# A change to a kernel

A Trainium2 kernel in raw Bass. Each change is traced through the code before it is run; then its result is given, and at the end why.

## The inputs

From the reference program:

~~~python
D_MODEL = 1024
BATCH = 1
SEQ = 512
DEPTH = 1
DEC_BATCH = 8
DEC_SEQ = 16
PAST_LEN = 128
CHUNK = 64
D_CONV = D_MODEL
CONV_W = 3
RET_HEADS = 4
RET_DK = D_MODEL // RET_HEADS
RET_DV = D_MODEL // RET_HEADS
D_RET_V = RET_HEADS * RET_DV
D_MIX = D_MODEL
ROPE_BASE = 10000.0
PEER_HEADS = 8
N_KEYS = 128
N_EXPERTS = N_KEYS * N_KEYS
PEER_TOPK = 16
D_KEY = 256
D_HALF = D_KEY // 2
PEER_BLOCK = 128
EPS = 1e-6
IN_SPLITS = (D_CONV, D_CONV, D_CONV, RET_HEADS * RET_DK, RET_HEADS * RET_DK, D_RET_V, D_RET_V, D_MIX, D_MIX)
D_IN = 3 * D_CONV + 2 * RET_HEADS * RET_DK + 2 * D_RET_V + 2 * D_MIX
kernel_name = 'hybrid_conv_retention_peer_stream_step'
_drawn_inputs = setup_inputs
def setup_inputs(seed: int = 0) -> dict:
    key = jax.random.key(seed)
    ks = jax.random.split(key, 15)
    nrm = jax.random.normal
    f32 = jnp.float32
    return {
        'x_prompt': nrm(ks[0], (BATCH, SEQ, D_MODEL), f32),
        'x_sample': nrm(ks[1], (DEC_BATCH, DEC_SEQ, D_MODEL), f32),
        'state_conv': nrm(ks[2], (DEPTH, DEC_BATCH, CONV_W - 1, D_CONV), f32),
        'state_ret': nrm(ks[3], (DEPTH, DEC_BATCH, RET_HEADS, RET_DK, RET_DV), f32) * RET_DK ** -0.5,
        'norm1_g': 1.0 + 0.02 * nrm(ks[4], (DEPTH, D_MODEL), f32),
        'w_in': nrm(ks[5], (DEPTH, D_MODEL, D_IN), f32) * D_MODEL ** -0.5,
        'conv_w': nrm(ks[6], (DEPTH, CONV_W, D_CONV), f32) * CONV_W ** -0.5,
        'w_out': nrm(ks[7], (DEPTH, D_MIX, D_MODEL), f32) * D_MIX ** -0.5,
        'norm2_g': 1.0 + 0.02 * nrm(ks[8], (DEPTH, D_MODEL), f32),
        'peer_wq': nrm(ks[9], (DEPTH, D_MODEL, PEER_HEADS * D_KEY), f32) * D_MODEL ** -0.5,
        'peer_subkeys': nrm(ks[10], (DEPTH, 2, N_KEYS, D_HALF), f32) * D_HALF ** -0.5,
        'peer_u': nrm(ks[11], (DEPTH, N_EXPERTS, D_MODEL), f32) * D_MODEL ** -0.5,
        'peer_v': nrm(ks[12], (DEPTH, N_EXPERTS, D_MODEL), f32) * PEER_HEADS ** -0.5,
        'final_g': 1.0 + 0.02 * nrm(ks[13], (D_MODEL,), f32),
    }
def setup_inputs(seed=0):
    import zlib
    import numpy as np
    out = dict(_drawn_inputs(seed))
    spreads = {}
    factors = {}
    for name, (base, spread) in spreads.items():
        noise = np.random.default_rng([zlib.crc32(name.encode()), seed]).standard_normal(out[name].shape)
        drawn = base * np.exp(spread * noise) if base else spread * noise
        out[name] = __import__('jax').numpy.asarray(drawn.astype(out[name].dtype))
    for name, factor in factors.items():
        out[name] = (out[name] * factor).astype(out[name].dtype)
    return out
~~~

## The kernel

This version passes the check below. Parts that the changes do not touch are left out, as marked.

~~~python
from contextlib import ExitStack
import numpy as np
import concourse.bass as bass
from concourse import mybir
from concourse.alu_op_type import AluOpType as ALU
F32 = mybir.dt.float32
F32R = mybir.dt.float32r
BF16 = mybir.dt.bfloat16
U32 = mybir.dt.uint32
ACT = mybir.ActivationFunctionType
AX = mybir.AxisListType
ds = bass.ds
P = 128
D = 1024
KT = D // P
PROMPT, STREAMS, STEP = 512, 8, 16
T = PROMPT + STREAMS * STEP
TT = T // P
PT = PROMPT // P
HALF = T // 2
PAST = 128
CONV_W = 3
HEADS, DK, DV = 4, 256, 256
PH, NKEY, TOPK = 8, 128, 16
SIDES = 2 * PH
KW = 6
GROUP = 4
# ... lines 28 to 30 left out
A_MIX = 9 * KT
# ... lines 32 to 37 left out
LOWEST = -3.0e38
NS = 2
ND = TT - NS
SD = NS * P
TD = T - SD
NB = TD // GT
ROWS = NS * P
PAIR = 2
NPAIR = ROWS // PAIR
SLOTS = 14
UP_BANKS = 2
EXP_AT = (10, 23, 48, 74, 99)
SCORES_AT = {1: 11, 2: 24, 3: 58, 4: 84}
# ... lines 51 to 56 stand in the diff
NPAIR_U = 4 * GAP
def rows_order():
    order = [("u", r) for r in range(PAIR)]
# ... lines 60 to 105 left out
class Line:
    def __init__(self, eng, sem):
        self.eng, self.sem, self.base, self.n = eng, sem, 0, 0
    def turn(self, i, per):
        self.start, self.per = self.base + self.n, per
        self.base, self.n = self.start + i * per, 0
    def close(self, turns):
        assert self.n == self.per, (self.n, self.per)
        self.base, self.n = self.start + turns * self.per, 0
# ... lines 115 to 117 left out
    def then(self, ins):
        self.mark(ins)
        self.eng.wait_ge(self.sem, self.base + self.n)
# ... lines 121 to 127 stand in the diff
            return nc.alloc_sbuf_tensor_at(f"b{names[0]}", shape, dt, offset=off)
        def take(cursor, shape, dt):
            n = int(np.prod(shape[1:])) * (2 if dt == BF16 else 4)
            n = (n + 31) // 32 * 32
            t = at(cursor[0], shape, dt)
# ... lines 133 to 135 left out
        def sem(name):
            return ctx.enter_context(nc.semaphore(name))
        base = [(nc.sbuf_base + 63) // 64 * 64]
        h_from = base[0]
        h_hi = take(base, [P, KT, T], F32R)
        h_lo = take(base, [P, KT, T], F32R)
        x = take(base, [P, TT, D], F32)
        raw = take(base, [P, GROUP, D], F32)
        wa_from = base[0]
        wa_hi = [take(base, [P, D], F32R) for _ in range(GROUP)]
# ... lines 146 to 151 stand in the diff
        rms = take(base, [P, TT], F32)
        rstd = take(base, [P, TT], F32)
        eps = take(base, [P, 1], F32)
        nothing = take(base, [P, 1], F32)
        after = base[0]
        r = [after]
        yret = take(r, [P, KT, T], F32)
# ... lines 159 to 193 left out
        wb = [top - 8 * D * 4]
        assert c[0] <= wb[0]
        wb_hi, wb_lo = [], []
        for u in range(GROUP):
            wb_hi.append(take(wb, [P, D], F32R))
            wb_lo.append(take(wb, [P, D], F32R))
# ... lines 200 to 206 stand in the diff
        k1T = take(k, [P, TD], F32)
        k2T = take(k, [P, TD], F32)
        wT = take(k, [P, TD], F32)
        iotaK = take(k, [P, NKEY], F32)
        iota16 = take(k, [P, TOPK], F32)
        skT = take(k, [P, 2, NKEY], F32)
        row_id = take(k, [P, NS, PH * TOPK], U32)
        row_g = take(k, [P, NS, PH * TOPK], F32)
# ... lines 215 to 247 left out
        ps = ctx.enter_context(nc.psum_tensor("ps", [P, 8, 512], F32))
        gates = nc.dram_tensor("gates", [NB, P, NKEY, GT], F32).ap()
        acts = nc.dram_tensor("acts", [NKEY, P, TD], F32).ap()
# ... lines 251 to 258 left out
        peer_consts = sem("retrieval_consts_loaded")
        x_loaded = [sem(f"x_loaded{i}") for i in range(TT)]
# ... lines 261 to 264 left out
        xs_ready = sem("xs_ready")
# ... lines 266 to 307 left out
        gt_stored = [sem(f"gt_stored{i}") for i in range(2)]
        g_loaded = [sem(f"g_loaded{v}") for v in range(2)]
        al_loaded = [sem(f"al_loaded{v}") for v in range(2)]
# ... lines 311 to 316 stand in the diff
        row_done = sem("row_added")
        y_ready = sem("y_ready")
        y_stored = [sem(f"y_stored{i}") for i in range(2)]
        fin_loaded = sem("fin_loaded")
        N_W0 = A_MIX
        N_WQ = N_W0 + N_WOUT
        A_U = A_MIX + A_WQ
        A_V = A_U + NKEY
# ... lines 325 to 328 left out
        def _(sp):
            def tile_in(u, src, turn_, first=False):
                if not first:
                    sp.wait_ge(lo_ready, turn_ * GROUP + (u + 1 - GROUP))
# ... lines 333 to 338 stand in the diff
                tile_in(u, io["w_in"][u, :, :], 0, first=True)
            for t, n in ((cos, "cos"), (sin, "sin"), (g16, "g16"), (ones, "ones"), (g2, "norm2_g")):
                sp.dma_start(t[:, :], io[n]).then_inc(ret_consts, 16)
            sp.dma_start(kcol[:, :, :].rearrange("p a b -> p (a b)"), io["kcol"]).then_inc(ret_consts, 16)
            for u in range(GROUP):
                tile_in(u, io["w_in"][GROUP + u, :, :], 1)
            def state_of(name, h, s):
                return io[name][ds(h, 1), :, s, :, :].rearrange("o p a b -> (o p) a b")
            def states_out(g, which):
                for s in which:
                    sp.wait_ge(st_ready, g * (1 + STREAMS) + (s + 1))
                    if s == 0:
                        sp.dma_start(io["sp_out"][ds(g, 1), :, :, :].rearrange("o p a b -> (o p) (a b)"),
                                     sp_new[:, :]).then_inc(sp_stored, 16)
                    else:
                        sp.dma_start(state_of("ss_out", g, s - 1), s_in[:, s - 1, :, :]).then_inc(st_stored[s - 1], 16)
            STATES = {4: range(3), 5: range(3, 6), 6: range(6, 9)}
# ... lines 356 to 361 stand in the diff
                        for dst, n, w in ((dec, "dec", PROMPT), (dec_s, "dec_s", P), (gq, "gq", P)):
                            sp.dma_start(dst[:, :], io[n][:, ds(h * w - w, w)]).then_inc(tabs_loaded, 16)
                    if not first:
                        states_out(h - 2, STATES.get(t, ()))
                    if t == 7:
                        for s in range(STREAMS):
                            if not first:
                                sp.wait_ge(st_stored[s], h * 16 - 16)
                            sp.dma_start(s_in[:, s, :, :], state_of("s_in", h - 1, s)).then_inc(s_loaded[s], 16)
            head_in(1, True)
            with sp.Fori(2, HEADS + 1) as h:
                head_in(h, False)
# ... lines 374 to 386 stand in the diff
                else:
                    sp.wait_ge(a_used, A_MIX + i - 3)
                sp.dma_start(raw[:, i % GROUP, :], src).then_inc(loaded[i % GROUP], 16)
            def acts_out(e):
                sp.wait_ge(evac, A_U + e + 1)
                sp.dma_start(tile_of(acts, e), spill[:, e % 2, :]).then_inc(a_stored[e % 2], 16)
# ... lines 393 to 401 left out
            for i in range(2):
                sp.wait_ge(gt_stored[i], 16 * (NB // 2))
                sp.wait_ge(a_stored[i], 16 * (NKEY // 2))
            def group_in(g):
                if g >= 2:
                    sp.wait_ge(p_ready, (g - 1) * GROUP)
                src = gates[:, :, g * GROUP:(g + 1) * GROUP, :].rearrange("b p k t -> p b (k t)")
                sp.dma_start(gr[:, g % 2, :, :, :].rearrange("p b k t -> p b (k t)"), src).then_inc(g_loaded[g % 2], 16)
                src = acts[g * GROUP:(g + 1) * GROUP, :, :].rearrange("k p t -> p k t")
                sp.dma_start(al[:, g % 2, :, :], src).then_inc(al_loaded[g % 2], 16)
# ... lines 412 to 419 left out
            sp.wait_ge(row_done, ROWS)
            sp.dma_start(fin_g[:, :], io["final_g"]).then_inc(fin_loaded, 16)
            for tt in range(TT):
                sp.wait_ge(y_ready, tt + 1)
                sp.dma_start(io["y"][tt * P:(tt + 1) * P, :], fin_y[:, tt % 2, :]).then_inc(y_stored[tt % 2], 16)
            sp.wait_ge(y_stored[0], 16 * ((TT + 1) // 2))
            sp.wait_ge(y_stored[1], 16 * (TT // 2))
        @block.gpsimd
        def _(pool):
# ... lines 429 to 452 left out
                low(A, u, N_W0 + GROUP + u)
            for n, (kind, r_) in enumerate(ORDER):
# ... lines 455 to 466 stand in the diff
        def _(act):
            def high_a(u, n, a, ring_free=True):
# ... lines 469 to 479 left out
            def out_of_psum(dst, par, func, a):
                act.wait_ge(a_used, a + 1)
                nc.scalar.activation(two(dst), tile_psum(par), func).then_inc(evac, 1)
            def norm_row(which, tt):
# ... lines 484 to 488 left out
                nc.scalar.activation(rms[:, tt:tt + 1], ss[:, tt:tt + 1], ACT.Sqrt, bias=eps[:, 0:1],
                                     scale=1.0 / D).then_inc(rms_ready, 1)
            def scale_rows(which, tt, xs_):
# ... lines 492 to 494 left out
                nc.scalar.activation(xs_[:, tt % 2, :], x[:, tt, :], ACT.Copy,
                                     scale=rstd[:, tt:tt + 1]).then_inc(xs_ready, 1)
            act.dma_start(ident[:, :], io["ident"]).then_inc(consts, 16)
            act.dma_start(g1[:, :], io["norm1_g"]).then_inc(consts, 16)
            act.wait_ge(eps_ready, 1)
            for tt in range(TT):
                act.wait_ge(x_loaded[tt], 16)
# ... lines 502 to 507 left out
            def retention_step(g, t):
                if t in (1, 2):
                    for tt in range(4) if t == 1 else [4]:
                        act.wait_ge(kvT_done, g * TT + (tt + 1))
                        nc.scalar.activation(kv[:, tt, :], ps[:, 4 + tt % 4, :], ACT.Copy).then_inc(kv_ready, 1)
                if t == 4:
                    for et in range(2):
                        act.wait_ge(o_done, g * 2 + (et + 1))
                        nc.scalar.activation(o_sb[:, et, 0:PROMPT], ps[:, 6 - 2 * et, :], ACT.Copy).then_inc(o_ready, 1)
                if t == 7:
                    act.wait_ge(cross_done, g * STREAMS + STREAMS)
                    for et in range(2):
                        nc.scalar.activation(o_sb[:, et, PROMPT:T], ps[:, 7 - 2 * et, 0:P], ACT.Copy).then_inc(o_ready, 1)
# ... lines 521 to 523 left out
            def retention_end(g):
                act.wait_ge(st_ready, g * 9 + 9)
                act.wait_ge(ms_done, g + 1)
                nc.scalar.activation(two(sq[0]), ps[:, 5:8:2, 0:HALF], ACT.Sqrt, bias=eps[:, 0:1]).then_inc(orms_ready, 1)
            def head_tile(h, t, first=False, second=False):
# ... lines 529 to 536 left out
                if t < 4:
                    dst = qk_raw[:, t, :]
# ... lines 539 to 542 left out
                elif t < 6:
                    dst = vT[:, t - 4, :]
                else:
                    dst = yret[:, ds(h * 2 + (t - 6), 1), :].rearrange("p o t -> p (o t)")
                out_of_psum(dst, t % 2, ACT.Silu if t >= 6 else ACT.Copy, h * 8 + t)
            def gb_tile(t):
                a = HEADS * 8 + t
                high_a((t + 2) % GROUP, a + 2, a + 2)
                if t == 0:
                    retention_end(HEADS - 2)
                    act.wait_ge(qk_ready, 2 * HEADS)
# ... lines 554 to 567 left out
            def conv_tile(ct, u, first=False):
                if u == 0 and not first:
                    act.wait_ge(c_used, ct)
                out_of_psum(c_in[:, u, :], u % 2, ACT.Sigmoid if u == 3 else ACT.Copy, ct * GROUP + (HEADS * 8 + KT + u))
            def conv_tiles(ct, first=False):
                for u in range(GROUP):
                    a = ct * GROUP + (HEADS * 8 + KT + u)
                    high_a((u + 2) % GROUP, a + 2, a + 2)
                    if first and u == 0:
                        act.wait_ge(gate_used, KT)
                        act.dma_start(convw[:, :, :].rearrange("p a b -> p (a b)"), io["conv_w"]).then_inc(conv_consts, 16)
                        act.dma_start(sconv[:, :, :].rearrange("p a b -> p (a b)"), io["state_conv"]).then_inc(conv_consts, 16)
# ... lines 580 to 586 left out
            for s in [sp_stored] + st_stored:
                act.wait_ge(s, 16 * HEADS)
# ... lines 589 to 600 left out
            act.dma_start(io["newc"], newc[:, :, :].rearrange("p a b -> p (a b)")).then_inc(out_stored, 16)
            for tt in range(TT):
                act.wait_ge(acc_added, 2 * (tt + 1))
                norm_row(1, tt)
                if tt < TT - 1:
                    scale_rows(1, tt, xs2)
# ... lines 607 to 613 stand in the diff
            for s in range(SIDES):
                out_of_psum(qpT[:, s, :], s % 2, ACT.Copy, A_MIX + s)
            def up_evac(e):
# ... lines 617 to 619 left out
                nc.scalar.activation(spill[:, e % 2, :], ps[:, 2 + e % UP_BANKS, 0:TD], ACT.Gelu).then_inc(evac, 1)
# ... lines 621 to 626 left out
            def gate_out(n):
# ... lines 628 to 634 left out
                src = ps[:, 4 + n % 4, :].rearrange("p (t k) -> p k t", t=4)
                at_ = (n % 8) * 4
                nc.scalar.activation(gts[blk_ % 2][:, :, at_:at_ + 4], src, ACT.Copy).then_inc(gt_ready, 1)
# ... lines 638 to 656 left out
            for tt in range(TT):
                if tt < NS:
                    act.wait_ge(row_done, (tt + 1) * P)
                else:
                    act.wait_ge(acc_added, 10 + 2 * (tt - NS + 1))
                norm_row(2, tt)
        @block.vector
        def _(dve):
            line = Line(dve, dve_chain)
            def then(ins, s, value):
                ins.then_inc(s, 1)
                dve.wait_ge(s, value)
# ... lines 669 to 678 left out
            def split_rows(which, tt, hf_, gain):
                for b in range(2):
# ... lines 681 to 684 left out
                    src = ps[:, b, :].rearrange("p (k t) -> p k t", k=4)
# ... lines 686 to 699 left out
            def rotate(h, src, dst, n):
                a, b = qk_raw[:, src, :], qk_raw[:, src + 1, :]
                line.then(nc.vector.tensor_tensor(dst[:, 0, :], a, cos[:, :], ALU.mult))
                line.then(nc.vector.tensor_tensor(dst[:, 1, :], a, sin[:, :], ALU.mult))
                line.then(nc.vector.tensor_tensor(a, b, sin[:, :], ALU.mult))
# ... lines 705 to 717 stand in the diff
                    bank, n = [5, 6, 7, 4, 5][j], att_n[j]
# ... lines 719 to 724 stand in the diff
                for s in range(KW - PT):
                    stream_keys(g, s)
# ... lines 727 to 732 stand in the diff
                then(nc.vector.tensor_scalar(kw[:, (PT + s) % KW, :], kv[:, PT, 0:DK], key_decay(g, PT + s), None,
                                             ALU.mult), kw_ready, g * 12 + (PT + s + 1))
            def prompt_state(g, first):
                dve.wait_ge(st_done, g * 9 + 1)
                if not first:
                    dve.wait_ge(sp_stored, g * 16)
                then(nc.vector.tensor_copy(sp_new[:, :], ps[:, 6, :]), st_ready, g * 9 + 1)
# ... lines 740 to 748 left out
            def outputs(g):
# ... lines 750 to 758 left out
                for et in range(2):
                    yr = yret[:, ds(g * 2 + et, 1), :].rearrange("p o t -> p (o t)")
                    line.then(nc.vector.tensor_tensor(o_sb[:, et, :], o_sb[:, et, :], r_, ALU.mult))
                    then(nc.vector.tensor_tensor(yr, yr, o_sb[:, et, :], ALU.mult), yret_ready, g * 2 + (et + 1))
            def gb_times(t):
                dve.wait_ge(evac, HEADS * 8 + t + 1)
# ... lines 765 to 781 stand in the diff
            line.close(1)
            with dve.Fori(2, HEADS) as h:
# ... lines 784 to 802 stand in the diff
            uv = ub[:, 2 + PROMPT:UB].rearrange("p (b s) -> p b s", b=STREAMS)
            C_PER = 2 + 1 + 3 + 1 + 3 + 1
# ... lines 805 to 812 stand in the diff
                line.then(nc.vector.tensor_tensor(uv[:, :, 2:], streams_of(cc[:, PROMPT:T]), streams_of(ch[:, PROMPT:T]), ALU.mult))
                line.then(nc.vector.tensor_copy(uv[:, :, 0:2], sconv[:, ds(ct, 1), :].rearrange("p o (b s) -> p (o b) s", b=STREAMS)))
                w = [convw[:, ds(ct, 1), i:i + 1].rearrange("p o t -> p (o t)") for i in range(CONV_W)]
# ... lines 816 to 843 stand in the diff
                        between[n // 2]()
            def norm_step(tt):
                if tt < TT:
                    row_factor(1, tt)
                if tt:
# ... lines 849 to 859 stand in the diff
                every = list(enumerate(zip(rows, less)))
                settle()
                for s, (row, _) in every:
                    last = nc.vector.max(values[:, s, 0:8], row)
                line.then(last)
                settle()
                for s, (row, low) in every:
                    last = nc.vector.match_replace(low, values[:, s, 0:8], row, LOWEST)
                line.then(last)
                settle()
                for s, (row, low) in every:
                    nc.vector.max(values[:, s, 8:16], low)
                    last = nc.vector.max_index(places[:, s, 0:8], values[:, s, 0:8], row)
                line.then(last)
                settle()
                for s, (_, low) in every:
                    last = nc.vector.max_index(places[:, s, 8:16], values[:, s, 8:16], low)
# ... lines 877 to 921 left out
            def picks_out(tt):
# ... lines 923 to 927 left out
                nc.vector.tensor_copy(wT[:, tok], ps[:, 4, 2 * P:3 * P]).then_inc(pickT_used, 1)
                dve.wait_ge(pickT_used, i + 1)
            acc = ps[:, 0:2, :].rearrange("p a b -> p (a b)")
            def dot(r_):
                n = PLACE["u", r_]
                dve.wait_ge(row_in[n % SLOTS], 16 * (n // SLOTS + 1))
# ... lines 934 to 936 left out
            def pair_step(b):
                for i in range(PAIR):
# ... lines 939 to 947 left out
                    dve.wait_ge(row_in[n % SLOTS], 16 * (n // SLOTS + 1))
# ... lines 949 to 982 left out
            for tt in range(NS, TT):
                first = (tt - NS) * GAP
# ... lines 985 to 1021 left out
        def _(pe):
            def product(u, par, n, a, wait_evac=True, rows_from=None):
# ... lines 1024 to 1026 left out
                for hv in range(2):
# ... lines 1028 to 1032 left out
                    for k in range(KT):
# ... lines 1034 to 1036 left out
                        last = nc.tensor.matmul(out, wa_lo[u][:, cols], h_hi[:, k, tok], start=False, stop=(k == KT - 1))
                last.then_inc(a_used, 1)
            def by_token(lhs, rhs, stage, odd, ready, first=False, between=()):
                between = list(between)
                for n in range(10):
                    tt, dh = n // 2, n % 2
# ... lines 1043 to 1047 left out
                    for i, ((lh, ll), (rh, rl)) in enumerate(zip(lhs, rhs)):
# ... lines 1049 to 1053 left out
                        last = nc.tensor.matmul(out, lh[:, tok], rl[:, cols], start=False, stop=e_)
# ... lines 1055 to 1057 left out
            def turn_rows(which, tt, xs_):
                pe.wait_ge(xs_ready, which * TT + tt + 1)
                for b in range(2):
                    if tt:
                        pe.wait_ge(h_ready if which else h_split, which * 2 * TT + 2 * (tt - 1) + b + 1)
                    for k in range(4):
                        cols = slice((4 * b + k) * P, (4 * b + k + 1) * P)
                        last = nc.tensor.transpose(ps[:, b, k * P:(k + 1) * P], xs_[:, tt % 2, cols], ident[:, :])
# ... lines 1066 to 1071 left out
            def turn_kv(tt):
                for i, src in enumerate((kT[:, 0, :], kT[:, 1, :], vT[:, 0, :], vT[:, 1, :])):
                    last = nc.tensor.transpose(ps[:, 4 + tt % 4, i * P:(i + 1) * P], src[:, tt * P:(tt + 1) * P], ident[:, :])
                last.then_inc(kvT_done, 1)
            def score(j):
                n, bank, q0 = att_n[j], [5, 6, 7, 4, 5][j], j * P
                for d in range(2):
                    last = nc.tensor.matmul(ps[:, bank, 0:n], kT[:, d, q0:q0 + P], qT[:, d, q0:q0 + n],
                                            start=(d == 0), stop=(d == 1))
                last.then_inc(att_done, 1)
            def stream(g, s):
                pe.wait_ge(s_loaded[s], g * 16 + 16)
                for et in range(2):
                    for d in range(2):
                        last = nc.tensor.matmul(
# ... lines 1087 to 1093 left out
                for d in range(2):
                    last = nc.tensor.matmul(ps[:, bank, d * DV:(d + 1) * DV], kw[:, (PT + s) % KW, d * P:(d + 1) * P],
                                            kv[:, PT, DK:DK + DV], start=True, stop=True)
                last.then_inc(st_done, 1)
            def retention_step(g, t, first=False):
# ... lines 1099 to 1117 left out
                if t == 3:
                    pe.wait_ge(att_ready, g * 5 + 5)
                    for et in range(2):
                        cols = slice(DK + et * P, DK + (et + 1) * P)
                        for j in range(PT):
                            last = nc.tensor.matmul(ps[:, 6 - 2 * et, j * P:PROMPT], kv[:, j, cols],
                                                    att[:, att_at[j]:att_at[j] + att_n[j]], start=(j == 0), stop=(j == PT - 1))
                        last.then_inc(o_done, 1)
                if t == 4:
                    pe.wait_ge(o_ready, g * 4 + 2)
                    pe.wait_ge(kw_ready, g * 12 + PT)
                    for d in range(2):
                        for j in range(PT):
                            last = nc.tensor.matmul(ps[:, 6, d * DV:(d + 1) * DV], kw[:, j, d * P:(d + 1) * P],
                                                    kv[:, j, DK:DK + DV], start=(j == 0), stop=(j == PT - 1))
                    last.then_inc(st_done, 1)
# ... lines 1134 to 1140 left out
                if t == 7:
                    pe.wait_ge(sq_ready, g * 2 + 2)
                    for hv in range(2):
                        for et in range(2):
                            last = nc.tensor.matmul(ps[:, 5 + 2 * hv, 0:HALF], ones[:, :],
                                                    sq[et][:, hv * HALF:(hv + 1) * HALF], start=(et == 0), stop=(et == 1))
                    last.then_inc(ms_done, 1)
# ... lines 1148 to 1170 left out
            pe.wait_ge(evac, A_MIX)
            pe.wait_ge(yret_ready, 2 * HEADS)
            by_token([(m_hi[:, kk, :], m_lo[:, kk, :]) for kk in range(KT)], wb + wa, 0, 0, w_out_ready, first=True,
                     between=[lambda tt=tt: norm_step(tt) for tt in range(TT)])
            norm_step(TT)
            def plain_tile(i):
                n = N_WQ + i
# ... lines 1178 to 1183 stand in the diff
                    pe.wait_ge(evac, A_MIX + s - 1)
                for hv in range(2):
                    for k in range(KT):
# ... lines 1187 to 1193 stand in the diff
                    pe.wait_ge(s_used, tt)
                if tt > NS:
                    pe.wait_ge(pickT_used, tt - NS)
                for s in range(SIDES):
                    last = nc.tensor.matmul(ps[:, 4 + s // 4, (s % 4) * NKEY:(s % 4 + 1) * NKEY],
                                            qpT[:, s, tt * P:(tt + 1) * P], skT[:, s % 2, :], start=True, stop=True)
                last.then_inc(s_done, 1)
            def picks_turned(tt):
                pe.wait_ge(pick_ready, tt - NS + 1)
                for i in range(3):
                    last = nc.tensor.transpose(ps[:, 4, i * P:(i + 1) * P], pick[:, i, :], ident[:, :])
                last.then_inc(pickT_done, 1)
            def up(e):
# ... lines 1207 to 1209 left out
                for k in range(KT):
                    last = nc.tensor.matmul(ps[:, 2 + e % UP_BANKS, 0:TD], w[:, k * P:(k + 1) * P], h2[:, k, SD:T],
                                            start=(k == 0), stop=(k == KT - 1))
                last.then_inc(a_used, 1)
            def scatter(blk_):
                par = blk_ % 2
                pe.wait_ge(onehot_ready, blk_ + 1)
                for q in range(2):
# ... lines 1218 to 1222 left out
                    for w in range(4):
                        b = q * 4 + w
                        last = nc.tensor.matmul(ps[:, 4 + n % 4, w * NKEY:(w + 1) * NKEY], eq2[:, par, b, :],
                                                ew[:, par, b, :], start=True, stop=True)
                    last.then_inc(onehot_used, 1)
# ... lines 1228 to 1240 left out
            for e in range(NKEY):
                w = plain_tile(A_WQ + NKEY + e)
                pe.wait_ge(p_ready, e + 1)
                for i in range(ND):
                    for dh in range(2):
                        last = nc.tensor.matmul(ps[:, 2 + 2 * i + dh, :], p32[:, e % GROUP, i * P:(i + 1) * P],
                                                w[:, dh * 512:(dh + 1) * 512], start=(e == 0), stop=(e == NKEY - 1))
                last.then_inc(a_used, 1)
# ... lines 1249 to 1252 left out
def kernel(x_prompt, x_sample, state_conv, state_ret, norm1_g, w_in, conv_w, w_out, norm2_g,
# ... lines 1254 to 1259 left out
    x = np.concatenate([np.asarray(x_prompt).reshape(-1, D), np.asarray(x_sample).reshape(-1, D)])
    arrays = {
        "x": x,
        "w_in": column_tiles(w_in[0])[w_in_order()],
        "w_out": np.asarray(w_out[0]).reshape(KT, P, D),
        "wq": column_tiles(peer_wq[0]),
        "u_t": np.asarray(peer_u[0]).reshape(NKEY, P, KT, P).transpose(0, 3, 2, 1).reshape(NKEY, P, D),
# ... lines 1267 to 1274 stand in the diff
        "s_in": np.asarray(state_ret[0]).reshape(STREAMS, HEADS, 2, P, DV).transpose(1, 3, 0, 2, 4),
        "skT": np.asarray(peer_subkeys[0]).transpose(2, 0, 1).reshape(P, -1),
    }
    arrays.update(tables())
    arrays = {k: np.ascontiguousarray(v) for k, v in arrays.items()}
    nc = bacc.Bacc("TRN2", target_bir_lowering=False, num_devices=1)
    io, named = {}, {}
    for name, a in arrays.items():
        named["in_" + name] = a
        io[name] = nc.dram_tensor("in_" + name, a.shape, mybir.dt.from_np(a.dtype), kind="ExternalInput").ap()
    for name, shape in OUTS.items():
        io[name] = nc.dram_tensor("out_" + name, shape, F32, kind="ExternalOutput").ap()
# ... lines 1287 to 1290 left out
    sp = got["out_sp_out"].transpose(0, 2, 1, 3).reshape(1, 1, HEADS, DK, DV)
# ... lines 1292 to 1294 left out
~~~

## The check

Each version is built for the chip and then run in the instruction-level simulator with its race detector on. The run must end, and the outputs must be finite and agree with the reference within bounds. A version can fail by a data race, a semaphore race, a deadlock, NaN or inf, wrong values, a read of memory that it has not written, or a refusal by the build. The simulator fills memory that was never written with NaN and refuses most reads of bytes that still belong to an earlier tile.

## Change 1, to the kernel above

~~~diff
--- before.py
+++ after.py
@@ -51,6 +51,12 @@
 PICKT_AT = {2: 51, 3: 77, 4: 102}
 GATE_AT = 104
 GAP = 12
+TURN_IN = (3, 3, 2, 3, 2, 2, 2, 1)
+PER_HEAD = sum(TURN_IN)
+PER_CONV = 6
+TURNED_GB = 2 + PER_HEAD
+TURNED_CONV = HEADS * PER_HEAD + TURNED_GB
+N_CONV = (NKEY - TURNED_CONV) // PER_CONV
 def pair_at(b):
     gap = b // GAP
     return (25, 51, 77)[gap] + b % GAP if gap < 3 else GATE_AT + 2 * (b - 3 * GAP)
@@ -121,7 +127,8 @@
 def build_program(nc, io):
     ctx = ExitStack()
     with ctx:
-        io["v_rows"] = io["peer_v"].rearrange("e p d -> (e p) d")
+        v_rows = io["peer_v"].rearrange("e p d -> (e p) d")
+        u_rows = nc.dram_tensor("u_rows", [NKEY * P, D], F32).ap()
         names = [0]
         def at(off, shape, dt):
             names[0] += 1
@@ -146,6 +153,8 @@
         wa_lo = [take(base, [P, D], F32R) for _ in range(GROUP)]
         ident = take(base, [P, P], F32)
         ones = take(base, [P, P], F32)
+        u_in = [x[:, i, :] for i in range(3)]
+        u_turned = [x[:, 3 + i, :] for i in range(2)]
         g1 = take(base, [P, KT], F32)
         g2 = take(base, [P, KT], F32)
         ss = take(base, [P, TT], F32)
@@ -200,7 +209,6 @@
         h2 = at(h_from, [P, KT, T], F32)
         xs2 = at(h_from + KT * T * 4, [P, 2, D], F32)
         h_row = at(h_from + KT * T * 4 + 8192, [P, NS, D], F32)
-        g_row = at(h_from + KT * T * 4 + 16384, [P, D], F32)
         slot_from = [wa_from + i * 8192 for i in range(4)] + [top - 16384, top - 8192, h_from + KT * T * 4]
         slots = [at(o_ + 4 * D * half, [P, D], F32) for o_ in slot_from for half in range(2)]
         k = [after]
@@ -311,6 +319,11 @@
         a_stored = [sem(f"a_stored{i}") for i in range(2)]
         p_ready = sem("p_ready")
         rows_ready = sem("row_numbers_ready")
+        u_loaded = [sem(f"u_tile_loaded{i}") for i in range(3)]
+        turned = sem("u_tile_turned")
+        u_stored = [sem(f"u_rows_stored{i}") for i in range(2)]
+        hrow_done = sem("h_rows_done")
+        hrow_ready = sem("h_rows_ready")
         row_in = [sem(f"row_loaded{i}") for i in range(SLOTS)]
         dot_one = sem("row_dot_done")
         act_done = sem("row_gelu_done")
@@ -333,6 +346,19 @@
                 sp.dma_start(raw[:, u, :], src).then_inc(loaded[u], 16)
             def tile_of(t, i):
                 return t[ds(i, 1), :, :].rearrange("o p f -> (o p) f")
+            u_rows_of = u_rows.rearrange("(e n i) (b f) -> e b i n f", e=NKEY, n=4, b=4)
+            def turn_out(m, r=0, per=0):
+                sp.wait_ge(turned, r * per + (m + 1))
+                src = u_turned[m % 2].rearrange("p (n f) -> p n f", n=4)
+                for b in range(4):
+                    dst = u_rows_of[ds(r * per + m, 1), b, :, :, :].rearrange("o i n f -> (o i) n f")
+                    sp.dma_start(dst, src[32 * b:32 * b + 32, :, :]).then_inc(u_stored[m % 2], 16)
+            def turn_in(m, r=0, per=0, first=False):
+                if not first:
+                    sp.wait_ge(turned, r * per + (m - 2))
+                sp.dma_start(u_in[m % 3], tile_of(io["u_t"], r * per + m)).then_inc(u_loaded[m % 3], 16)
+                if not first:
+                    turn_out(m - 3, r, per)
             for tt in range(TT):
                 sp.dma_start(x[:, tt, :], io["x"][tt * P:(tt + 1) * P, :]).then_inc(x_loaded[tt], 16)
             for u in range(GROUP):
@@ -356,6 +382,11 @@
             def head_in(h, first, states=True):
                 for t in range(8):
                     tile_in(t % GROUP, tile_of(io["w_in"], h * 8 + t), h * 2 + t // GROUP)
+                    if first and t == 0:
+                        sp.wait_ge(xs_ready, TT)
+                    for i in range(TURN_IN[t]):
+                        n = sum(TURN_IN[:t]) + i
+                        turn_in(n, 0 if first else h - 1, PER_HEAD, first and n < 3)
                     if t == 3:
                         if not first:
                             sp.wait_ge(qg_ready, h * 2 - 2)
@@ -374,13 +405,24 @@
             for t in range(8):
                 n = (HEADS + 1) * 8 + t
                 tile_in(t % GROUP, io["w_in"][n, :, :], n // GROUP)
+                for i in range(TURN_IN[t] + (t in (5, 6))):
+                    turn_in(HEADS * PER_HEAD + sum(TURN_IN[:t]) + (t > 5) + (t > 6) + i)
                 states_out(HEADS - 1, STATES.get(t, ()))
             with sp.Fori((HEADS + 2) * 2, A_MIX // GROUP) as i:
                 for u in range(GROUP):
                     tile_in(u, tile_of(io["w_in"], i * GROUP + u), i)
+                    for j in range(PER_CONV * u // GROUP, PER_CONV * (u + 1) // GROUP):
+                        turn_in(TURNED_CONV + j, i - (HEADS + 2) * 2, PER_CONV)
             for i in range(N_WOUT // GROUP):
                 for u in range(GROUP):
                     tile_in(u, io["w_out"][i * GROUP + u, :, :], N_W0 // GROUP + i)
+                if i == 0:
+                    for e in range(NKEY - 3, NKEY):
+                        turn_out(e)
+                    for b in range(2):
+                        sp.wait_ge(u_stored[b], 64 * (NKEY // 2))
+                    for tt in range(TT):
+                        sp.dma_start(x[:, tt, :], io["x"][tt * P:(tt + 1) * P, :]).then_inc(x_loaded[tt], 16)
             def plain_in(i, src):
                 if i < GROUP:
                     sp.wait_ge(lo_ready, N_WQ + i - 3)
@@ -455,12 +497,14 @@
                 if kind == "u" and r_ % P == 0:
                     pool.wait_ge(rows_ready, r_ // P + 1)
                 if n == 0:
+                    for i in range(2):
+                        pool.wait_ge(u_stored[i], 64 * (NKEY // 2))
                     pool.wait_ge(a_used, A_MIX + 1)
                 if n >= SLOTS:
                     had, r_had = ORDER[n - SLOTS]
                     pool.wait_ge(dot_one if had == "u" else row_done, r_had + 1)
                 nc.gpsimd.indirect_dma_start(
-                    slots[n % SLOTS][:, :], None, io["u_rows"] if kind == "u" else io["v_rows"],
+                    slots[n % SLOTS][:, :], None, u_rows if kind == "u" else v_rows,
                     bass.IndirectOffsetOnAxis(ap=row_id[:, r_ // P, r_ % P:r_ % P + 1], axis=0),
                 ).then_inc(row_in[n % SLOTS], 16)
         @block.scalar
@@ -607,7 +651,7 @@
             act.wait_ge(out_stored, 16)
             scale_rows(1, TT - 1, xs2)
             for t, n in ((skT[:, :, :].rearrange("p a b -> p (a b)"), "skT"), (iota16[:, :], "iota16"),
-                         (iotaK[:, :], "iota128"), (g_row[:, :], "norm2_row")):
+                         (iotaK[:, :], "iota128")):
                 if n == "skT":
                     act.wait_ge(h_ready, 4 * TT)
                 act.dma_start(t, io[n]).then_inc(peer_consts, 16)
@@ -705,13 +749,20 @@
                 line.then(nc.vector.tensor_tensor(dst[:, 0, :], dst[:, 0, :], a, ALU.subtract))
                 line.then(nc.vector.tensor_tensor(a, b, cos[:, :], ALU.mult))
                 then(nc.vector.tensor_tensor(dst[:, 1, :], dst[:, 1, :], a, ALU.add), qk_ready, h * 2 + n)
+            def turn(m, n, r=0, per=0):
+                for i in range(m, m + n):
+                    dve.wait_ge(u_loaded[i % 3], r * (per // 3 * 16) + 16 * (i // 3 + 1))
+                    if i >= 2 or not isinstance(r, int):
+                        dve.wait_ge(u_stored[i % 2], r * (per // 2 * 64) + 64 * (i // 2))
+                    nc.vector.transpose(u_turned[i % 2].rearrange("p (n k j) -> p n k j", n=4, k=KT),
+                                        u_in[i % 3].rearrange("p (k n i) -> p n k i", k=KT, n=4)).then_inc(turned, 1)
             def rotate_q(h):
                 dve.wait_ge(evac, h * 8 + 2)
                 rotate(h, 0, qT, 1)
             def rotate_k(h):
                 dve.wait_ge(evac, h * 8 + 4)
                 rotate(h, 2, kT, 2)
-            def scores(g):
+            def scores(g, r):
                 dve.wait_ge(tabs_loaded, g * 48 + 48)
                 for j in range(PT + 1):
                     dve.wait_ge(att_done, g * 5 + (j + 1))
@@ -719,6 +770,8 @@
                     then(nc.vector.tensor_tensor(att[:, att_at[j]:att_at[j] + n], ps[:, bank, 0:n],
                                                  dec[:, 0:n] if j < PT else dec_s[:, :], ALU.mult),
                          att_ready, g * 5 + (j + 1))
+                    if j in (2, 4):
+                        turn(j // 4, 1, r, PER_HEAD)
                 for s in range(PT):
                     then(nc.vector.tensor_scalar(kw[:, s, :], kv[:, s, 0:DK], key_decay(g, s), None, ALU.mult),
                          kw_ready, g * 12 + (s + 1))
@@ -727,6 +780,7 @@
                 for i in range(2):
                     then(nc.vector.tensor_tensor(qg[i], qT[:, i, PROMPT:T], gq[:, :], ALU.mult),
                          qg_ready, g * 2 + (i + 1))
+                turn(2, 2, r, PER_HEAD)
             def key_decay(g, s):
                 return kcol[:, ds(g, 1), s:s + 1].rearrange("p o t -> p (o t)")
             def stream_keys(g, s):
@@ -765,17 +819,27 @@
                 nc.vector.tensor_tensor(yret[:, t, :], yret[:, t, :], qk_raw[:, t % GROUP, :],
                                         ALU.mult).then_inc(gate_used, 1)
             dve.wait_ge(ret_consts, 16 * 6)
+            turn(0, 6)
             rotate_q(0)
+            turn(6, 6)
             rotate_k(0)
+            turn(12, 6)
             def head_round(h, first):
                 g = h - 1
-                scores(g)
+                scores(g, h)
                 rotate_q(h)
+                turn(4, 2, h, PER_HEAD)
                 rotate_k(h)
+                turn(6, 2, h, PER_HEAD)
                 prompt_state(g, first)
+                turn(8, 2, h, PER_HEAD)
                 for s in range(STREAMS):
                     stream_state(g, s)
+                    if s % 2 == 0:
+                        turn(10 + s // 2, 1, h, PER_HEAD)
+                turn(14, 2, h, PER_HEAD)
                 outputs(g)
+                turn(16, 2, h, PER_HEAD)
             R_PER = 2 * 5 + 1 + 3 + 2
             line.turn(0, R_PER)
             head_round(1, True)
@@ -784,19 +848,28 @@
                 line.turn(h - 2, R_PER)
                 head_round(h, False)
             line.close(HEADS - 2)
-            scores(HEADS - 1)
+            scores(HEADS - 1, HEADS)
+            n_gb = HEADS * PER_HEAD
             for t in range(4):
                 gb_times(t)
+                turn(n_gb + 4 + t, 1)
             prompt_state(HEADS - 1, False)
+            turn(n_gb + 8, 2)
             for s in range(2):
                 stream_state(HEADS - 1, s)
+                turn(n_gb + 10 + s, 1)
             gb_times(4)
             gb_times(5)
             for s in range(2, STREAMS):
                 stream_state(HEADS - 1, s)
+                if s % 2:
+                    turn(n_gb + 11 + s // 2, 1)
+            turn(n_gb + 15, 2)
             outputs(HEADS - 1)
+            turn(n_gb + 17, 1)
             gb_times(6)
             gb_times(7)
+            turn(n_gb + 18, 2)
             dve.wait_ge(conv_consts, 16 * 2)
             dve.wait_ge(gate_used, KT)
             line.then(nc.vector.memset(ub[:, 0:2], 0.0))
@@ -805,8 +878,7 @@
             cvs = cv[:, 2 + PROMPT:UB].rearrange("p (b s) -> p b s", b=STREAMS)[:, :, 0:STEP]
             def streams_of(t):
                 return t.rearrange("p (b s) -> p b s", b=STREAMS)
-            with dve.Fori(0, KT) as ct:
-                line.turn(ct, C_PER)
+            def conv_round(ct, turning):
                 cc, ch, cb, ga = (c_in[:, i, :] for i in range(4))
                 dve.wait_ge(evac, ct * 4 + (HEADS * 8 + KT + 2))
                 line.then(nc.vector.tensor_tensor(ub[:, 2:2 + PROMPT], cc[:, 0:PROMPT], ch[:, 0:PROMPT], ALU.mult))
@@ -816,28 +888,47 @@
                 line.then(nc.vector.tensor_scalar(cv[:, 0:CW], ub[:, 0:CW], w[0], None, ALU.mult))
                 line.then(nc.vector.scalar_tensor_tensor(cv[:, 0:CW], ub[:, 1:1 + CW], w[1], cv[:, 0:CW], ALU.mult, ALU.add))
                 line.then(nc.vector.scalar_tensor_tensor(cv[:, 0:CW], ub[:, 2:2 + CW], w[2], cv[:, 0:CW], ALU.mult, ALU.add))
+                if turning:
+                    turn(TURNED_CONV + 0, 2, ct, PER_CONV)
                 nr = newc[:, ds(ct, 1), :].rearrange("p o t -> p (o t)")
                 line.then(nc.vector.tensor_copy(nr[:, 0:2], ub[:, PROMPT:PROMPT + 2]))
                 nc.vector.tensor_copy(nr[:, 2:].rearrange("p (b s) -> p b s", b=STREAMS), uv[:, :, STEP:]).then_inc(newc_ready, 1)
+                if turning:
+                    turn(TURNED_CONV + 2, 1, ct, PER_CONV)
                 dve.wait_ge(newc_ready, ct + 1)
                 dve.wait_ge(evac, ct * 4 + (HEADS * 8 + KT + 3))
                 line.then(nc.vector.tensor_tensor(y[:, 0:PROMPT], cv[:, 0:PROMPT], cb[:, 0:PROMPT], ALU.mult))
                 line.then(nc.vector.tensor_tensor(streams_of(y[:, PROMPT:T]), cvs, streams_of(cb[:, PROMPT:T]), ALU.mult))
+                if turning:
+                    turn(TURNED_CONV + 3, 1, ct, PER_CONV)
                 dve.wait_ge(evac, ct * 4 + (HEADS * 8 + KT + 4))
                 line.then(nc.vector.tensor_tensor(y[:, :], y[:, :], ga, ALU.mult))
                 nc.vector.tensor_tensor(y[:, :], y[:, :], yret[:, ds(ct, 1), :].rearrange("p o t -> p (o t)"), ALU.add).then_inc(c_used, 1)
                 dve.wait_ge(c_used, ct + 1)
+                if turning:
+                    turn(TURNED_CONV + 4, 1, ct, PER_CONV)
                 mh = m_hi[:, ds(ct, 1), :].rearrange("p o t -> p (o t)")
                 ml = m_lo[:, ds(ct, 1), :].rearrange("p o t -> p (o t)")
                 line.then(nc.vector.tensor_scalar(mh, y[:, :], 1.0, None, ALU.mult))
                 nc.vector.tensor_tensor(ml, y[:, :], mh.bitcast(F32), ALU.subtract).then_inc(m_ready, 1)
                 dve.wait_ge(m_ready, ct + 1)
-            line.close(KT)
+                if turning:
+                    turn(TURNED_CONV + 5, 1, ct, PER_CONV)
+            with dve.Fori(0, N_CONV) as ct:
+                line.turn(ct, C_PER)
+                conv_round(ct, True)
+            line.close(N_CONV)
+            with dve.Fori(N_CONV, KT) as ct:
+                line.turn(ct - N_CONV, C_PER)
+                conv_round(ct, False)
+            line.close(KT - N_CONV)
             def add_products(stage, odd, between=()):
                 between = list(between)
                 for n in range(10):
                     tt, dh = n // 2, n % 2
                     dve.wait_ge(acc_done, stage * 10 + (n + 1))
+                    if dh == 0:
+                        dve.wait_ge(x_loaded[tt], 32)
                     sl = x[:, tt, dh * 512:(dh + 1) * 512]
                     nc.vector.tensor_tensor(sl, sl, ps[:, acc_bank(n, odd), :], ALU.add).then_inc(acc_added, 1)
                     if n % 2 and n < 2 * len(between):
@@ -849,11 +940,15 @@
                     split_rows(1, tt - 1, None, g2)
             add_products(0, 0, [lambda tt=tt: norm_step(tt) for tt in range(TT)])
             norm_step(TT)
-            dve.wait_ge(peer_consts, 16 * 4)
+            dve.wait_ge(peer_consts, 16 * 3)
             dve.wait_ge(h_ready, 4 * TT)
             for tt in range(NS):
-                line.then(nc.vector.scalar_tensor_tensor(h_row[:, tt, :], x[:, tt, :], rstd[:, tt:tt + 1], g_row[:, :],
-                                                         ALU.mult, ALU.mult))
+                for b in range(2):
+                    dve.wait_ge(hrow_done, 2 * tt + b + 1)
+                    dst = h_row[:, tt, :].rearrange("p (b k j) -> p k b j", b=4, k=KT)[:, 4 * b:4 * b + 4, :, :]
+                    src = ps[:, 4 + 2 * tt + b, :].rearrange("p (k b j) -> p k b j", k=4, b=4)
+                    nc.vector.tensor_copy(dst, src).then_inc(hrow_ready, 1)
+            dve.wait_ge(hrow_ready, 2 * NS)
             def settle():
                 line.mark(nc.vector.memset(nothing[:, 0:1], 0.0))
             def top_sixteen(rows, less, values, places):
@@ -1178,6 +1273,12 @@
                 pe.wait_ge(loaded[i % GROUP], 16 * (n // GROUP + 1))
                 return raw[:, i % GROUP, :]
             pe.wait_ge(h_ready, 4 * TT)
+            for tt in range(NS):
+                for b in range(2):
+                    for k in range(4):
+                        last = nc.tensor.transpose(ps[:, 4 + 2 * tt + b, k * P:(k + 1) * P],
+                                                   h2[:, 4 * b + k, tt * P:(tt + 1) * P], ident[:, :])
+                    last.then_inc(hrow_done, 1)
             for s in range(SIDES):
                 w = plain_tile(s)
                 if s >= 2:
@@ -1187,7 +1288,8 @@
                         last = nc.tensor.matmul(ps[:, 2 * (s % 2) + hv, 0:HALF], w[:, k * P:(k + 1) * P],
                                                 h2[:, k, hv * HALF:(hv + 1) * HALF], start=(k == 0), stop=(k == KT - 1))
                 last.then_inc(a_used, 1)
-            pe.wait_ge(peer_consts, 16 * 4)
+            pe.wait_ge(peer_consts, 16 * 3)
+            pe.wait_ge(hrow_ready, 2 * NS)
             pe.wait_ge(evac, A_U)
             def scores(tt):
                 if tt:
@@ -1267,8 +1369,6 @@
         "peer_v": np.asarray(peer_v[0]).reshape(NKEY, P, D),
         "norm1_g": np.asarray(norm1_g[0]).reshape(KT, P).T,
         "norm2_g": np.asarray(norm2_g[0]).reshape(KT, P).T,
-        "u_rows": np.asarray(peer_u[0]),
-        "norm2_row": np.broadcast_to(np.asarray(norm2_g[0])[None, :], (P, D)),
         "final_g": np.broadcast_to(np.asarray(final_g)[None, :], (P, D)),
         "conv_w": np.asarray(conv_w[0]).reshape(CONV_W, KT, P).transpose(2, 1, 0).reshape(P, -1),
         "state_conv": np.asarray(state_conv[0]).reshape(STREAMS * 2, KT, P).transpose(2, 1, 0).reshape(P, -1),
~~~

### Trace

**Step 1. Inventory.**
- Constants: `TURN_IN`, `PER_HEAD`, `PER_CONV`, `TURNED_GB`, `TURNED_CONV`, `N_CONV`.
- `u_rows` becomes a DRAM scratch tensor; `v_rows` is a local name.
- `u_in` is x tiles 0 to 2, `u_turned` is x tiles 3 and 4. `g_row` goes.
- New semaphores: `u_loaded[3]`, `turned`, `u_stored[2]`, `hrow_done`, `hrow_ready`.
- SP: `turn_out` and `turn_in`, called in `head_in`, the gb loop and the conv loop; then the last stores and a reload of x.
- Pool: waits on `u_stored` before the first gather; the source names change.
- Act: one constant load fewer. DVE and PE: `peer_consts` 4 to 3.
- DVE: `turn`, spread over scores, rotations, states, outputs, gb, conv; the conv loop is split in two; `add_products` waits for `x_loaded` 32; `h_row` comes from PSUM.
- PE: transposes of `h2` into banks 4 to 7.
- Host: two arrays removed.

**Step 2. Counts.** The sum of `TURN_IN` is 3+3+2+3+2+2+2+1 = 18. `TURNED_GB` = 20, `TURNED_CONV` = 72+20 = 92, `N_CONV` = 36//6 = 6, and 92+36 = 128. SP loads 0..17 in `head_in(1)`, 18..71 for h = 2..4, 72..91 in gb (t=5 gives 85..87, t=6 gives 88..90, t=7 gives 91), and 92..127 in the six trips from 12 to 18. DVE turns 0..17 before the heads, 18 for each of `head_round(1..3)`, then 72..75 in `scores(HEADS - 1, HEADS)`, 76..79, 80..81, 82..83, 84..86, 87..88, 89, 90..91, then six per conv trip. The counts agree. Since 18 and 6 divide by both 2 and 3, `m % 3` and `m % 2` choose the same slots as the absolute index.

**Step 3. Layout.** `u_t` holds tile[p, k, expert]. Transposing 32×32 blocks gives out[32b+i, n, k, j] = U[n·32+i, k·128+32b+j]. The store puts it at row (e n i), column (b, k, j). `h_row` is written through `"p (b k j) -> p k b j"` from PSUM (k b j). Both have the same column permutation, so the dots agree. The Vector transpose works in 32×32 blocks, as the Trainium skill's VectorE page says, and both operands are SBUF fp32.

**Step 4. First write into x.** Could tile 0 land on x before the norm has read it? SP has `sp.wait_ge(xs_ready, TT)` at t=0 of the first head, before the loads; act reads x for row tt no later than the `scale_rows` that increments `xs_ready`. DVE writes x[3] only after `u_loaded`. Ordered.

**Step 5. Load slot reuse.** `turn_in` waits `turned >= r * per + (m - 2)`, so tile M-3 has been turned before tile M is loaded. For M=18 that is 16, covering tile 15. DVE waits `u_loaded[i % 3]` at r·96+16·(i//3+1); for tile 18 that is 112, seven loads (0,3,..,18). In conv, tile 92 needs 16·31 on semaphore 2, which is tiles 2,5,..,92. Correct.

**Step 6. Does the prologue hang?** Tile 5 needs tile 3 stored, issued in `turn_in(6)` at t=2. Tile 11 needs tile 9 stored, issued in `turn_in(12)` at t=4 behind `lo_ready` 9. Tile 17 needs tile 15 stored, which is in `turn_in(18)`, in `head_in(2)` behind `lo_ready` 13, that is, the low part of weight tile 12. Act makes that tile's high part at a=10, after evacuating tiles 8 and 9 into `qk_raw[0]` and `[1]`, which need `rotate_q(0)` and `rotate_k(0)`; and both rotations stand before `turn(12, 6)`. Part of `head_tile` and of pool's `low` is left out, but no cycle shows in the printed lines.

**Step 7. Store slot reuse on DVE.** The guard is:
`if i >= 2 or not isinstance(r, int): dve.wait_ge(u_stored[i % 2], r * (per // 2 * 64) + 64 * (i // 2))`.
Is every tile from 2 on guarded? In the prologue r=0 and i=0,1 have nothing before them, so the skip is right. In the Fori, h is a loop register, not an int, and the wait is emitted. But `head_round(1, True)` passes h=1, a Python int, into `scores(g, h)`, which calls `turn(j // 4, 1, r, PER_HEAD)`: at j=2 that is i=0, r=1, per=18. `i >= 2` is false and `isinstance(1, int)` is true, so no wait on `u_stored[0] >= 576` is emitted. This is tile 18, written to `u_turned[0]`, where tile 16 lay. At j=4, i=1 is tile 19 into `u_turned[1]`, over tile 17, unguarded as well.

**Step 8. Does anything else order the store of 16 before the write of 18?** The store is `turn_out(16)`, issued by `turn_in(19)` after the loads of tiles 18 and 19. DVE at tile 18 waits only `u_loaded[0] >= 112`, which covers the load of 18, issued on SP ahead of that store. Earlier DVE waits: tile 16 took `u_stored[0] >= 512` (tile 14) and tile 17 took `u_stored[1] >= 512` (tile 15). `tabs_loaded` comes from `head_in(1)` at t=3, before these. `att_done` comes from PE work on head 0, and no printed PE line waits on `u_stored`. The printed consumers of `u_stored` are `turn`, SP at the end and pool at the gathers. SP's `turned >= 17` orders the store after tile 16's write, not before tile 18's.

**Step 9. Tile 19 is looser still.** `turn_out(17)` follows the load of 20, behind `turned >= 18`, met when tile 17 is turned. DVE needs only the load of 19. Nothing makes the store of 17 even issued by then. The Trainium skill's DMA page leaves the completion semaphore as the only ordering, so queue position does not help. The DMA read of `u_turned` and the Vector write are unordered.

**Step 10. The same again.** `scores(HEADS - 1, HEADS)` passes r=4, an int: tiles 72 and 73 skip their waits on the stores of 70 and 71. Tiles 74 and on in gb have r=0 and i of 76 or more, or i=2,3 with r=4, and wait. Conv's ct is a register and waits.

**Step 11. Remaining places.** The reload of x follows `turn_out` for 125..127 and `u_stored` of 64·64 each, and `add_products` waits 32: closed. Gathers wait for all stores: closed. `peer_consts` has three loads and waits for 48. The transposes into banks 4 to 7 wait on `h_ready`, are read under `hrow_done`, and PE waits `hrow_ready` before scores: closed.

**Step 12. Weighing.** The missing wait in `head_round(1)` leaves a DMA read and a Vector write of the same x bytes unordered, on every build. It comes early in the run, and a detector that works by ordering should report it even where timing happens to be kind. Wrong rows in `u_rows` would be the later consequence. The forecast is a data race on `u_turned`.

Verdict before the run: it fails with a data race (chance of passing: 6 in 100).

### Result

The version failed with a data race.

~~~text
RaceCondition: Single-core race (core 0)
WRITE(b3_51) without proper synchronization with prior op READ(b3_51) that updates u_rows_stored0 to 528, but this WRITE only waited on u_rows_stored0 >= 512. The prior op is SDMA packets on HWDGE queue of SP (qSPDynamicHW) engines 0,1,2,3,4,5,6,7,8,9,10,11,12,13,14,15 (#123 on engine 0).
Prior Instruction I-390 :  SP DMACopy out=[dt.float32@u_rows_set:R[SP_tmp_388][[1024, 32], [32768, 4], [1, 256]], R64[SP_bcreg1_lo:SP_bcreg1_hi]] in=[dt.float32@b3_51_set+3072:[[5120, 32], [256, 4], [1, 256]], R64[SP_bcreg1_lo:SP_bcreg1_hi]] queue=qSPDynamicHW mode=Copy oob_is_err=True cce_op=AluOpType.bypass single_packet=False ant_dge_precooked=True  update:S[u_rows_stored0]+=16
Current Instruction I-6138 : DVE StreamTranspose wait:S[u_tile_loaded0]>=112 out=[dt.float32@b3_51_set+3072:[[5120, 128], [1, 1024]]] in=[dt.float32@b3_51_set:[[5120, 128], [32, 4], [128, 8], [1, 32]]]  update:S[u_tile_turned]++1
~~~

## Trying a fix

Step 7 names the fault: `u_tile_loaded0` at 112 is tile 18, `u_rows_stored0` at 528 starts tile 16's store, and 576 is needed; r of 1 and 4 must wait. Two store waits also close cycles: tile 95 before `c_used`, tile 127 through `turn_out(125)` behind `lo_ready` 72.

~~~diff
--- before.py
+++ after.py
@@ -414,10 +414,10 @@
                     for j in range(PER_CONV * u // GROUP, PER_CONV * (u + 1) // GROUP):
                         turn_in(TURNED_CONV + j, i - (HEADS + 2) * 2, PER_CONV)
+            for e in range(NKEY - 3, NKEY):
+                turn_out(e)
             for i in range(N_WOUT // GROUP):
                 for u in range(GROUP):
                     tile_in(u, io["w_out"][i * GROUP + u, :, :], N_W0 // GROUP + i)
                 if i == 0:
-                    for e in range(NKEY - 3, NKEY):
-                        turn_out(e)
                     for b in range(2):
                         sp.wait_ge(u_stored[b], 64 * (NKEY // 2))
@@ -753,5 +753,5 @@
                 for i in range(m, m + n):
                     dve.wait_ge(u_loaded[i % 3], r * (per // 3 * 16) + 16 * (i // 3 + 1))
-                    if i >= 2 or not isinstance(r, int):
+                    if i >= 2 or not isinstance(r, int) or r > 0:
                         dve.wait_ge(u_stored[i % 2], r * (per // 2 * 64) + 64 * (i // 2))
                     nc.vector.transpose(u_turned[i % 2].rearrange("p (n k j) -> p n k j", n=4, k=KT),
@@ -900,6 +900,4 @@
                 line.then(nc.vector.tensor_tensor(y[:, 0:PROMPT], cv[:, 0:PROMPT], cb[:, 0:PROMPT], ALU.mult))
                 line.then(nc.vector.tensor_tensor(streams_of(y[:, PROMPT:T]), cvs, streams_of(cb[:, PROMPT:T]), ALU.mult))
-                if turning:
-                    turn(TURNED_CONV + 3, 1, ct, PER_CONV)
                 dve.wait_ge(evac, ct * 4 + (HEADS * 8 + KT + 4))
                 line.then(nc.vector.tensor_tensor(y[:, :], y[:, :], ga, ALU.mult))
@@ -907,5 +905,5 @@
                 dve.wait_ge(c_used, ct + 1)
                 if turning:
-                    turn(TURNED_CONV + 4, 1, ct, PER_CONV)
+                    turn(TURNED_CONV + 3, 2, ct, PER_CONV)
                 mh = m_hi[:, ds(ct, 1), :].rearrange("p o t -> p (o t)")
                 ml = m_lo[:, ds(ct, 1), :].rearrange("p o t -> p (o t)")
~~~

Tiles 18, 19, 72 and 73 now wait for 576 and 2304, all four DMAs of each store counted. Tile 95's slot needs `turn_out(93)`, behind `lo_ready` 48 and likely act's high part at a=45, after `c_used` 1; turning it after `c_used` opens that cycle. The last stores now precede the `w_out` loads. The turn order and counts stay. The left-out act and PE lines could still hide a cycle in the head rounds. Chance of passing: 77 in 100.

The patched version passed the check.

The passing run confirms the guard as a cure. It does not prove the other hunks, never run alone: that the waits "close cycles" is stated as fact, but rests on a guess at how left-out lines tie act's high part to pool's `low`. Those hunks also add order: tile 95 turns after `c_used`, and the `w_out` loads wait for all 128 turns. The patched version was not run on a chip.

## Why change 1 failed

The deciding rule is in the Trainium skill's DMA page: the full completion count of a DMA's semaphore is the ordering a kernel author has. A Vector write therefore has to be ordered after the completion of every earlier DMA that reads the bytes it overwrites. Before the change there was nothing to protect: SP did not use x tiles 3 and 4 as staging, and `u_rows` came from the host.

A run on a chip could leave wrong rows in `u_rows`: a late store would send tile 18's data to tile 16's rows of `u_rows`, depending on timing.

The trace in hindsight. The forecast was right, by the right cause. Steps 7 and 8 decided it, and they hold.

The first run settles tile 18 on slot 0. Tile 19 (step 9) and tiles 72 and 73 (step 10) were not reached there; the patched version guards all three with the same line, and it passed.

Step 6 tested for a hang in the prologue alone and leaned on partly hidden `head_tile` and `low`. The conv trips got no such test: there the turn of tile 95 preceded `c_used`, yet needed the store of 93, issued behind `lo_ready` 48. Tile 127 and the store of 125, behind `lo_ready` 72, have the same shape. Whether either closes a cycle partly rests on left-out lines, and no run shows it: the patched version reorders both places, and the guard was not run without that.

To carry over. When a condition skips a buffer-reuse wait, check that it holds only where the slot has not been used before or where another wait already orders the reuse. If it tests whether a round index is a Python int, trace every unrolled call with a non-zero int round, such as a peeled first or last loop trip, and check that its first slots are still ordered after the DMA stores of what they held before.
